# A change to a kernel

A Trainium2 kernel in raw Bass for eight cores. Each change is traced through the code before it is run; then its result is given, and at the end why.

## The inputs

From the reference program:

~~~python
D_MODEL = 4096
BATCH = 4
SEQ = 2048
DEPTH = 1
SGU_WIDTH = D_MODEL
SGU_GROUPS = 16
SGU_GROUP_DIM = SGU_WIDTH // SGU_GROUPS
CHUNK = 128
DIFF_HEADS = 16
DIFF_HEAD_DIM = D_MODEL // (2 * DIFF_HEADS)
DIFF_V_DIM = 2 * DIFF_HEAD_DIM
DIFF_QK_WIDTH = DIFF_HEADS * 2 * DIFF_HEAD_DIM
DIFF_WIDTH = DIFF_HEADS * DIFF_V_DIM
Q_BLOCK = 128
D_FF = 11008
CONV_WIDTH = 3
EPS = 1e-6
NEG_INF = -1e30
IN_SPLITS = (SGU_WIDTH, SGU_WIDTH, DIFF_QK_WIDTH, DIFF_QK_WIDTH, DIFF_WIDTH, SGU_WIDTH, DIFF_WIDTH)
IN_WIDTH = sum(IN_SPLITS)
kernel_name = "hybrid_sgu_diffattn_convffn_adaln"
def setup_inputs(seed: int = 0) -> dict:
    key = jax.random.key(seed)
    ks = jax.random.split(key, 24)
    L, D, F = DEPTH, D_MODEL, D_FF
    nrm = lambda k, shape, s: jax.random.normal(k, shape, jnp.float32) * s
    return {
        "x": nrm(ks[0], (BATCH, SEQ, D), 1.0),
        "c": nrm(ks[1], (BATCH, D), 1.0),
        "w_ada": nrm(ks[2], (L, D, 6 * D), 0.5 * D ** -0.5),
        "b_ada": nrm(ks[3], (L, 6 * D), 0.02),
        "norm1_g": 1.0 + nrm(ks[4], (L, D), 0.02),
        "norm2_g": 1.0 + nrm(ks[5], (L, D), 0.02),
        "w_in": nrm(ks[6], (L, D, IN_WIDTH), D ** -0.5),
        "sgu_norm_g": 1.0 + nrm(ks[7], (L, SGU_WIDTH), 0.02),
        "w_spatial": nrm(ks[8], (L, SGU_GROUPS, CHUNK, CHUNK), CHUNK ** -0.5),
        "b_spatial": 1.0 + nrm(ks[9], (L, SGU_GROUPS, CHUNK), 0.02),
        "q_norm_g": 1.0 + nrm(ks[10], (L, DIFF_HEAD_DIM), 0.02),
        "k_norm_g": 1.0 + nrm(ks[11], (L, DIFF_HEAD_DIM), 0.02),
        "lambda_q1": nrm(ks[12], (L, DIFF_HEAD_DIM), 0.1),
        "lambda_k1": nrm(ks[13], (L, DIFF_HEAD_DIM), 0.1),
        "lambda_q2": nrm(ks[14], (L, DIFF_HEAD_DIM), 0.1),
        "lambda_k2": nrm(ks[15], (L, DIFF_HEAD_DIM), 0.1),
        "subln_g": 1.0 + nrm(ks[16], (L, DIFF_V_DIM), 0.02),
        "w_out": nrm(ks[17], (L, D, D), D ** -0.5),
        "w_ff_up": nrm(ks[18], (L, D, 2 * F), D ** -0.5),
        "conv_w": nrm(ks[19], (L, CONV_WIDTH, 2 * F), CONV_WIDTH ** -0.5),
        "conv_b": nrm(ks[20], (L, 2 * F), 0.02),
        "w_ff_down": nrm(ks[21], (L, F, D), F ** -0.5),
    }
~~~

## The kernel

This version passes the check below. Parts that the changes do not touch are left out, as marked.

~~~python
import math
from contextlib import ExitStack
import numpy as np
import concourse.bass as bass
import concourse.mybir as mybir
from concourse.bass_utils import run_bass_kernel_spmd
F32 = mybir.dt.float32
BF16 = mybir.dt.bfloat16
I32 = mybir.dt.int32
AF = mybir.ActivationFunctionType
ALU = mybir.AluOpType
AX = mybir.AxisListType
EPS = 1e-6
NEG = -30000.0
M0 = 8.0
LAMBDA_INIT = 0.8 - 0.6 * math.exp(-0.3 * 0)
AW = 53208
class Role:
    def __init__(self, c, r):
        S = c.S
        self.r = r
        self.halo = 2 if r else 0
        self.tL = c.MA - 2 if r else 0
        self.tE = S if r else c.MA
        self.sp = (self.tL // 128) * 128
        self.nctx = self.tE
        self.nl = self.tE - self.tL
        self.nout = self.nl - self.halo
        self.lo = self.tL - self.sp
        self.nLh = self.nctx - self.sp
        self.nN = self.sp
        self.nkb = (self.nctx + 127) // 128
        self.chunks = list(range(self.sp // 128, self.nkb))
        self.kp = [min(128, self.nctx - 128 * b) for b in range(self.nkb)]
class Cfg:
    def __init__(self, D=4096, H=16, S=2048, F=11008, B=4, MA=1122):
        self.D, self.H, self.S, self.F, self.B, self.MA = D, H, S, F, B, MA
        self.FC = D // 128
        self.NB = S // 128
        self.FFC = F // 128
        assert D == 256 * H and F % 256 == 0
        self.roles = [Role(self, 0), Role(self, 1)]
        self.NLM = max(r.nl for r in self.roles)
        self.NOM = max(r.nout for r in self.roles)
        o = {}
        n = 0
        for name, w in [("cT", self.FC), ("bada", 6 * self.FC), ("n1g", self.FC), ("n2g", self.FC),
                        ("sgug", self.FC), ("qg", 1), ("kg", 1), ("lam", 4), ("subg", 2),
                        ("convw", 3 * 2 * self.FFC), ("convb", 2 * self.FFC), ("eps", 1),
                        ("bt", self.H * self.NB), ("tri", 128), ("idf", 128)]:
            o[name] = (n, w)
            n += w
        self.coff = o
        self.NCST = n
        self.narrow = [2.0 ** (-8.0 * (h + 1) / H) * 128 > 45.0 for h in range(H)]
class Sem:
    def __init__(self, h, name):
        self.h, self.name, self.count = h, name, 0
class Buf:
    __slots__ = ("name", "last_w", "readers")
    def __init__(self, name, after=()):
        self.name, self.last_w, self.readers = name, None, {}
        for b in after:
            for o in list(b.readers.values()) + ([b.last_w] if b.last_w is not None else []):
                key = ("dma", o.idx) if o.is_dma else o.eng
                p = self.readers.get(key)
                if p is None or p.idx < o.idx:
                    self.readers[key] = o
class Op:
    __slots__ = ("eng", "fns", "deps", "sem", "val", "needs_sig", "is_dma", "idx")
class SemPool:
    def __init__(self, nc, stack):
        self.nc, self.stack, self.h = nc, stack, []
    def get(self, i):
        while len(self.h) <= i:
            self.h.append(self.stack.enter_context(self.nc.semaphore(f"s{len(self.h)}")))
        return self.h[i]
class Prog:
    ENG = ("pe", "act", "dve", "pool", "sp")
    def __init__(self, pool):
        self.pool_ = pool
        self.nsem = 0
        self.q = {e: [] for e in self.ENG}
        self.nops = 0
    def sem(self, name):
        s = Sem(self.pool_.get(self.nsem), name + "_" + str(self.nsem))
        self.nsem += 1
        return s
    def op(self, eng, fns, reads=(), writes=(), dsem=None, deps=(), acc=False):
        if callable(fns):
            fns = [fns]
        o = Op()
        o.eng, o.fns, o.is_dma = eng, fns, dsem is not None
        o.sem = o.val = None
        o.needs_sig = False
        o.idx = self.nops
        self.nops += 1
        dd = {}
        for d in deps:
            if d is not None:
                dd[id(d)] = d
        for b in reads:
            if b.last_w is not None:
                dd[id(b.last_w)] = b.last_w
        for b in writes:
            if b.last_w is not None and not (acc and b.last_w.eng == eng and not b.last_w.is_dma):
                dd[id(b.last_w)] = b.last_w
            for r in b.readers.values():
                if not (r.eng == "pe" and eng == "pe" and not r.is_dma):
                    dd[id(r)] = r
        o.deps = list(dd.values())
        for d in o.deps:
            d.needs_sig = True
        key = ("dma", o.idx) if o.is_dma else eng
        for b in reads:
            b.readers[key] = o
        for b in writes:
            b.last_w = o
            b.readers = {}
        if o.is_dma:
            o.sem = dsem
            dsem.count += 16 * len(fns)
            o.val = dsem.count
            o.needs_sig = True
        self.q[eng].append(o)
        return o
# ... lines 127 to 161 left out
class Arena:
    def __init__(self, ap, start, end, after=()):
        self.ap, self.top, self.end, self.after = ap, start, end, list(after)
        self.bufs = []
    def alloc(self, shape, dt):
        n = 1
        for s in shape[1:]:
            n *= s
        words = n if dt == F32 else (n + 1) // 2
        off = self.top
        self.top += words
        assert self.top <= self.end, f"arena overflow {self.top} > {self.end}"
        v = self.ap[0:shape[0], off:off + words]
        if dt != F32:
            v = v.bitcast(dt)[:, 0:n]
        if len(shape) == 3:
            v = v.rearrange("p (a b) -> p a b", a=shape[1])
        elif len(shape) == 4:
            v = v.rearrange("p (a b c) -> p a b c", a=shape[1], b=shape[2])
        return v
    def buf(self, name):
        b = Buf(name, self.after)
        self.bufs.append(b)
        return b
    def fits(self, words):
        return self.top + words <= self.end
class Ring:
    def __init__(self, P, A, name, n, shape, dt, with_sem=True):
        self.v = [A.alloc(shape, dt) for _ in range(n)]
        self.b = [A.buf(f"{name}{i}") for i in range(n)]
        self.s = [P.sem(f"{name}{i}") for i in range(n)] if with_sem else None
        self.n, self.i = n, 0
    def next(self):
        k = self.i % self.n
        self.i += 1
        return k
def even(n, mx):
    k = (n + mx - 1) // mx
    out, t = [], 0
    for i in range(k):
        w = (n - t + (k - i) - 1) // (k - i)
        out.append((t, w))
        t += w
    return out
def emit(P, c, R, T):
    D, H, S, F, FC, NB, FFC = c.D, c.H, c.S, c.F, c.FC, c.NB, c.FFC
    nl, nout, halo, lo, nLh, nN, nctx = R.nl, R.nout, R.halo, R.lo, R.nLh, R.nN, R.nctx
    chunks, nkb, kpart, tL = R.chunks, R.nkb, R.kp, R.tL
    NCH = len(chunks)
    arena, pb = T.arena, T.pb
    Bpb = [Buf(f"pb{i}") for i in range(8)]
    fcv = lambda ap: ap.rearrange("(fc p) t -> p fc t", p=128)
    SCALE = 128.0 ** -0.5
    r0 = R.r == 0
    SW = 2700
    SA = Arena(arena, 0, SW)
# ... lines 218 to 223 left out
    rvA = SA.alloc([128, NCH], F32); BrvA = Buf("rvA")
    sst = SA.alloc([128, NCH], F32); sst2 = SA.alloc([128, NCH], F32)
    ssq = SA.alloc([128, NCH, D // 256], F32); Bssq = Buf("ssq")
    wsum = SA.alloc([128, 2 * FFC], F32); Bwsum = Buf("wsum")
    mskt = SA.alloc([128, 256], BF16); Bmsk = Buf("msk")
    cst = SA.alloc([128, c.NCST], F32); Bcst = Buf("cst")
    WW = max(FC * 128, 4096)
    HLW = max(FC * nLh // 2, 16384)
    W0 = SW
    HL0 = SW + 3 * WW
    Z0 = HL0 + HLW
    STG = 5440
    ZN1 = AW - STG
    assert nN * FC // 2 <= ZN1 - Z0
    def cc(name, i=0, w=1):
        o, _ = c.coff[name]
        return cst[:, o + i:o + i + w]
# ... lines 241 to 243 left out
    epsc = cc("eps")
    P.op("sp", [lambda e: e.dma_start(out=cst, in_=T.cst_d)], writes=[Bcst], dsem=P.sem("cst"))
    P.op("sp", [lambda e: e.dma_start(out=mskt, in_=T.msk_d)], writes=[Bmsk], dsem=P.sem("msk"))
    P.op("dve", lambda e: e.memset(ones_f, 1.0), writes=[Bones])
    P.op("dve", lambda e: e.memset(ones_b, 1.0), writes=[Bones])
    P.op("dve", lambda e: e.memset(ssq, 0.0), writes=[Bssq])
    P.op("act", lambda e: e.activation(out=csil, in_=cc("cT", 0, FC), func=AF.Silu), reads=[Bcst], writes=[Bsil])
    PW = 512 if r0 else 256
    NPW = D // PW
    wslot, wbufs, wsem = {}, {}, {}
    for k in range(3):
        wslot[k] = arena[:, W0 + k * WW:W0 + k * WW + FC * 128].bitcast(BF16).rearrange("p (a b) -> p a b", a=FC)
        wbufs[k] = [Buf(f"w{k}")]
        wsem[k] = P.sem(f"w{k}")
    if r0:
        for k, a, bb in (("A", W0, wbufs[0] + wbufs[1]), ("B", Z0, [Buf("wB")])):
            wslot[k] = arena[:, a:a + FC * 256].bitcast(BF16).rearrange("p (a b) -> p a b", a=FC)
            wbufs[k] = bb
            wsem[k] = P.sem(f"w{k}")
    class WStream:
        def __init__(self):
            self.specs, self.slots, self.issued, self.pos, self.enabled = [], [], 0, 0, {0, 1, 2, "A"}
        def add(self, w_ap, c0, slots, w=256):
            n = len(self.specs)
            self.specs.append((w_ap, c0, w))
            self.slots.append(slots[self.nadd % len(slots)])
            self.nadd += 1
            return n
        def prefetch(self):
            while self.issued < len(self.specs):
                j = self.issued
                k = self.slots[j]
                if k not in self.enabled:
                    return
                for q in self.slots[self.pos:j]:
                    if any(b in wbufs[k] for b in wbufs[q]):
                        return
                w_ap, c0, w = self.specs[j]
                src = w_ap.rearrange("(kc p) c -> p kc c", p=128)[:, :, c0:c0 + w]
                P.op("pool", lambda e, k=k, src=src: e.dma_start(out=wslot[k], in_=src), writes=wbufs[k], dsem=wsem[k])
                self.issued += 1
        def take(self, i, pos=None):
            self.pos = i if pos is None else pos
            self.prefetch()
            assert self.issued > i
            k = self.slots[i]
            return wslot[k], list(wbufs[k])
    WS = WStream()
    WS.nadd = 0
    OU, OVA, OQ, OK_, OVB, OGA, OGB = [i * D for i in range(7)]
    NPV = D // 256
    wid = {}
    wide = ("A", "B") if r0 else (0, 1, 2)
    for name, off in (("vA", OVA), ("u", OU), ("K", OK_), ("V", OVB)):
        for p in range(NPW):
            wid[name, p] = WS.add(T.w_in, off + p * PW, wide, PW)
    if r0:
        WS.nadd = 0
    for p in range(NPV):
        wid["Q", p] = WS.add(T.w_in, OQ + p * 256, (2, 0, 1) if r0 else (0, 1, 2))
    WS.nadd = 0
    for h in range(H):
        wid["gA", h] = WS.add(T.w_in, OGA + h * 256, (0, 1))
        wid["gB", h] = WS.add(T.w_in, OGB + h * 256, (0, 1))
    WS.nadd = 0
    for p in range(NPV):
        wid["o", p] = WS.add(T.w_out, p * 256, (0, 1) if r0 else (0, 1, 3))
    WS.nadd = 0
    for q in range(F // 256):
        wid["ug", q] = WS.add(T.w_up, q * 256, (0, 1, 3))
        wid["uv", q] = WS.add(T.w_up, F + q * 256, (0, 1, 3))
    wslot[3] = wslot[2]
    wbufs[3] = [Buf("w3")]
    wsem[3] = wsem[2]
    bg = []
    def bg_pop(n=1):
        for _ in range(n):
            if bg:
                bg.pop(0)()
    pending = []
    def flush_pending(full=False):
        for _ in range(len(pending)):
            pending.pop(0)()
        while full and pending:
            pending.pop(0)()
    rr = {}
    def rot(name, banks):
        k = rr.get(name, 0)
        rr[name] = k + 1
        return banks[k % len(banks)]
    hist = []
    def mm_group(psap, pairs, reads, bank):
        n = len(pairs)
        fns = [(lambda e, l=l, r=r, i=i: e.matmul(psap, lhsT=l, rhs=r, start=(i == 0), stop=(i == n - 1)))
               for i, (l, r) in enumerate(pairs)]
        o = P.op("pe", fns, reads=reads, writes=[Bpb[bank]], acc=True)
        hist.append(o)
        return o
    P.op("dve", lambda e: e.tensor_tensor(out=lp, in0=cc("lam", 0, 2), in1=cc("lam", 2, 2), op=ALU.mult), reads=[Bcst], writes=[Blam])
    P.op("pe", lambda e: e.matmul(pb[5][:, 0:2], lhsT=ones_f, rhs=lp, start=True, stop=True), reads=[Blam, Bones], writes=[Bpb[5]])
    P.op("act", lambda e: e.activation(out=le, in_=pb[5][:, 0:2], func=AF.Exp), reads=[Bpb[5]], writes=[Blam])
    P.op("dve", lambda e: e.tensor_tensor(out=lt, in0=le[:, 1:2], in1=le[:, 0:1], op=ALU.subtract), reads=[Blam], writes=[Blam])
    P.op("dve", lambda e: e.tensor_scalar_add(out=neglam, in0=lt, scalar1=-LAMBDA_INIT), reads=[Blam], writes=[Blam])
    P.op("dve", lambda e: e.tensor_scalar_mul(out=subc, in0=cc("subg", 0, 2), scalar1=1.0 - LAMBDA_INIT), reads=[Bcst], writes=[Blam])
    P.op("dve", lambda e: e.tensor_tensor(out=wsum, in0=cc("convw", 0, 2 * FFC), in1=cc("convw", 2 * FFC, 2 * FFC), op=ALU.add), reads=[Bcst], writes=[Bwsum])
    P.op("dve", lambda e: e.tensor_tensor(out=wsum, in0=wsum, in1=cc("convw", 4 * FFC, 2 * FFC), op=ALU.add), reads=[Bcst], writes=[Bwsum])
    GB = [0, 1, 2, 3, 7]
    PCS = [(0, FC // 2), (FC // 2, FC * 3 // 4), (FC * 3 // 4, FC)]
    piece = lambda fc: sum(fc >= z for a, z in PCS[:-1])
    hL = arena[:, HL0:HL0 + FC * nLh // 2].bitcast(BF16).rearrange("p (a b) -> p a b", a=FC)
    tilesL = even(nLh, 384)
    BhT = [[Buf(f"hL{i}{q}") for q in range(3)] for i in range(len(tilesL))]
    BhL = [b for x in BhT for b in x]
    hLr = lambda a, b, hs=(0, 1, 2): [BhT[i][q] for i, (t0, tw) in enumerate(tilesL) if t0 < b and t0 + tw > a for q in hs]
    Zn = Arena(arena, Z0, ZN1)
    Zs = Arena(arena, ZN1, AW)
    GW = min(2048, D // 2)
    ad0 = Ring(P, Zn, "ad0", 4, [128, GW], F32)
    acc0 = Ring(P, Zn, "acc0", 1, [128, GW], F32, with_sem=False)
    rsL = Zn.alloc([128, nLh], F32)
    BrsL = [Zn.buf(f"rsL{i}") for i in range(len(tilesL))]
    tilesN = even(nN, 384) if nN else []
    XW = max(w for _, w in tilesL + tilesN)
    xin = Ring(P, Zs, "xin", 10, [128, XW], F32)
    rsN = Zs.alloc([128, max(nN, 1)], F32)
    xuse, xnext = [], [0]
    def x_issue(upto):
        while xnext[0] <= min(upto, len(xuse) - 1):
            i = xnext[0]
            fc, a, tw = xuse[i]
            k = i % xin.n
            P.op("sp", lambda e, k=k, fc=fc, a=a, tw=tw: e.dma_start(out=xin.v[k][:, 0:tw], in_=T.xT[fc * 128:(fc + 1) * 128, a:a + tw]),
                 writes=[xin.b[k]], dsem=xin.s[k])
            xnext[0] += 1
    def x_take(i):
        x_issue(i + xin.n - 2)
        return i % xin.n
    BrsN = [Zs.buf(f"rsN{i}") for i in range(len(tilesN))]
    def ada_units(ring, acc, cols, paced=False, eng="dve"):
        units = []
        todo = [(c0, gw, kc) for c0, gw in cols for kc in range(FC)]
        state = {"issued": 0}
        prev = []
        def issue(upto):
            while state["issued"] <= min(upto, len(todo) - 1):
                c0, gw, kc = todo[state["issued"]]
                k = ring.next()
                P.op("sp", lambda e, k=k, c0=c0, kc=kc, gw=gw: e.dma_start(out=ring.v[k][:, 0:gw], in_=T.w_ada[kc * 128:(kc + 1) * 128, c0:c0 + gw]), writes=[ring.b[k]], dsem=ring.s[k],
                     deps=hist[-3:-2] if paced else ())
                state["issued"] += 1
        for i, (c0, gw, kc) in enumerate(todo):
            def unit(i=i, c0=c0, gw=gw, kc=kc):
                issue(i + ring.n - 1)
                k = i % ring.n
                if kc == 0:
                    acc.next()
                a = (acc.i - 1) % acc.n
                if kc == 0:
                    while prev:
                        prev.pop(0)()
                    P.op(eng, lambda e: e.tensor_scalar(out=acc.v[a][:, 0:gw], in0=ring.v[k][:, 0:gw], scalar1=csil[:, kc:kc + 1], scalar2=None, op0=ALU.mult),
                         reads=[ring.b[k], Bsil], writes=[acc.b[a]])
                else:
                    P.op(eng, lambda e: e.scalar_tensor_tensor(out=acc.v[a][:, 0:gw], in0=ring.v[k][:, 0:gw], scalar=csil[:, kc:kc + 1], in1=acc.v[a][:, 0:gw],
                                                                 op0=ALU.mult, op1=ALU.add), reads=[ring.b[k], Bsil], writes=[acc.b[a]])
                if kc == FC - 1:
                    def fin():
                        j0 = c0 // 128
                        P.op("pe", [(lambda e, l=l: e.matmul(pb[6][:, j0 + l:j0 + l + 1], lhsT=acc.v[a][:, l * 128:(l + 1) * 128], rhs=ones_f[:, 0:1],
                                                             start=True, stop=True)) for l in range(gw // 128)],
                             reads=[acc.b[a], Bones], writes=[Bpb[6]], acc=True)
                    prev.append(fin)
            units.append(unit)
            if kc == FC - 1:
                units.append(lambda: None)
        def last():
            while prev:
                prev.pop(0)()
        units.append(last)
        return units
    def rsqrt(eng_out, src, n, reads, writes):
        P.op("act", lambda e: e.activation(out=eng_out, in_=src, func=AF.Ln, bias=epsc, scale=1.0 / n), reads=reads + [Bcst], writes=writes)
        P.op("act", lambda e: e.activation(out=eng_out, in_=eng_out, func=AF.Exp, scale=-0.5), writes=writes)
    late = []
    def stat_units(rs, Brs, tiles, t00):
        units = []
        for ti, (t0, tw) in enumerate(tiles):
            for fc in range(FC):
                def unit(ti=ti, t0=t0, tw=tw, fc=fc, ix=len(xuse)):
                    k = x_take(ix)
                    if fc == 0:
                        P.op("act", lambda e: e.activation(out=rs[:, t0:t0 + tw], in_=xin.v[k][:, 0:tw], func=AF.Square), reads=[xin.b[k]], writes=[Brs[ti]])
                    else:
                        P.op("act", lambda e: e.activation(out=xin.v[k][:, 0:tw], in_=xin.v[k][:, 0:tw], func=AF.Square), writes=[xin.b[k]])
                        P.op("pool", lambda e: e.tensor_tensor(out=rs[:, t0:t0 + tw], in0=rs[:, t0:t0 + tw], in1=xin.v[k][:, 0:tw], op=ALU.add),
                             reads=[xin.b[k]], writes=[Brs[ti]])
                units.append(unit)
                xuse.append((fc, t00 + t0, tw))
            def fin(ti=ti, t0=t0, tw=tw):
                bk = rot("st", [4, 5])
                P.op("pe", lambda e: e.matmul(pb[bk][:, 0:tw], lhsT=ones_f, rhs=rs[:, t0:t0 + tw], start=True, stop=True),
                     reads=[Brs[ti], Bones], writes=[Bpb[bk]])
                rsqrt(rs[:, t0:t0 + tw], pb[bk][:, 0:tw], D, [Bpb[bk]], [Brs[ti]])
            late.append((len(units) + 2, fin))
            if ti == len(tiles) - 1:
                units += [lambda: None, lambda: None]
            while late and (late[0][0] <= len(units) or ti == len(tiles) - 1):
                n, f = late.pop(0)
                units.insert(min(n, len(units)), f)
        return units
    def fill_units(hv, Bh, rs, Brs, tiles, t00, fcs):
        units = []
        hold = []
        for ti, (t0, tw) in enumerate(tiles):
            for fc in fcs:
                def unit(ti=ti, t0=t0, tw=tw, fc=fc, ix=len(xuse)):
                    k = x_take(ix)
                    xv = xin.v[k][:, 0:tw]
                    P.op("dve", lambda e: e.scalar_tensor_tensor(out=xv, in0=xv, scalar=s1c[:, fc:fc + 1], in1=rs[:, t0:t0 + tw], op0=ALU.mult, op1=ALU.mult),
                         reads=[Brs[ti], Bmod[piece(fc)]], writes=[xin.b[k]])
                    while hold:
                        hold.pop(0)()
                    hold.append(lambda: P.op("act", lambda e: e.activation(out=hv[:, fc, t0:t0 + tw], in_=xv, func=AF.Identity, bias=shift1(fc), scale=1.0),
                                             reads=[xin.b[k], Bmod[piece(fc)]], writes=[Bh[ti][piece(fc)]], acc=True))
                units.append(unit)
                xuse.append((fc, t00 + t0, tw))
            def flush():
                while hold:
                    hold.pop(0)()
            units.append(flush)
        return units
    def interleave(ua, us, z=None):
        na, ns = len(ua), len(us)
        z = z or na
        for i in range(na):
            ua[i]()
            for q in us[min(i, z) * ns // z:min(i + 1, z) * ns // z]:
                q()
    def pcols(a, z):
        w = (z - a) * 128
        return [(off + a * 128 + g, min(GW, w)) for off in (D, 0) for g in range(0, w, min(GW, w))]
    hcols = [pcols(a, z) for a, z in PCS]
    ua = ada_units(ad0, acc0, sum(hcols, []))
    cuts = [0] + [sum(len(c) for c in hcols[:i + 1]) * (FC + 1) + 1 for i in range(2)] + [len(ua)]
    us = stat_units(rsL, BrsL, tilesL, R.sp)
    uf = [fill_units(hL, BhT, rsL, BrsL, tilesL, R.sp, range(a, z)) for a, z in PCS]
    def mod1(q):
        a, z = PCS[q]
        P.op("dve", lambda e: e.tensor_tensor(out=modT[:, a:z], in0=pb[6][:, a:z], in1=cc("bada", a, z - a), op=ALU.add),
             reads=[Bpb[6], Bcst], writes=[Bmod[q]])
        P.op("dve", lambda e: e.tensor_tensor(out=modT[:, FC + a:FC + z], in0=pb[6][:, FC + a:FC + z], in1=cc("bada", FC + a, z - a), op=ALU.add),
             reads=[Bpb[6], Bcst], writes=[Bmod[q]], acc=True)
        P.op("dve", lambda e: e.scalar_tensor_tensor(out=s1c[:, a:z], in0=modT[:, FC + a:FC + z], scalar=1.0, in1=cc("n1g", a, z - a),
                                                     op0=ALU.add, op1=ALU.mult), reads=[Bcst], writes=[Bmod[q]])
    PB0 = [0, 1, 2, 3, 7, 4]
    NH = min(6, NCH)
    KH = PCS[1][1]
    def first_part(ci):
        wv, wb = WS.take(wid["vA", 0])
        b = chunks[ci]
        t0, M, bk = b * 128 - R.sp, kpart[b], PB0[ci]
        P.op("pe", [(lambda e, kc=kc: e.matmul(pb[bk][0:M, 0:PW], lhsT=hL[:, kc, t0:t0 + M], rhs=wv[:, kc, :], start=(kc == 0), stop=False)) for kc in range(KH)],
             reads=wb + hLr(t0, t0 + M, (0, 1)), writes=[Bpb[bk]], acc=True)
    interleave(ua[:cuts[1]], us, cuts[1] - 1)
    mod1(0)
    WS.prefetch()
    interleave(ua[cuts[1]:cuts[2]], uf[0])
    mod1(1)
    u3 = ua[cuts[2]:]
    n3 = len(u3) * 3 // 5
    interleave(u3[:n3], uf[1])
    n4 = len(u3) - n3
    for i, u in enumerate(u3[n3:]):
        u()
        for ci in range(i * NH // n4, (i + 1) * NH // n4):
            first_part(ci)
    if r0:
        wbufs["B"][0] = Buf("wB", ad0.b)
        WS.enabled.add("B")
        WS.prefetch()
    mod1(2)
    for u in uf[2]:
        u()
    ZnA = Arena(arena, Z0, ZN1, Zn.bufs)
    if nN:
        hN = ZnA.alloc([128, FC, nN], BF16)
        BhN = [ZnA.buf(f"hN{i}") for i in range(len(tilesN))]
        bg += stat_units(rsN, BrsN, tilesN, 0) + fill_units(hN, [[b, b, b] for b in BhN], rsN, BrsN, tilesN, 0, range(FC))
    def hblk(b):
        t0 = b * 128
        if t0 < R.sp:
            return hN, t0, [BhN[i] for i, (a, w) in enumerate(tilesN) if a < t0 + 128 and a + w > t0]
        return hL, t0 - R.sp, hLr(t0 - R.sp, t0 - R.sp + 128)
    DW = {}
    def store(key, out, in_, b, sem, eng="sp"):
        DW.setdefault(key, []).append(P.op(eng, lambda e: e.dma_start(out=out, in_=in_), reads=[b], dsem=sem))
    adW = min(1024 if r0 else 512, D)
    adcols = [(g, adW) for g in range(2 * D, 6 * D, adW)]
    if r0:
        ZnT = Arena(arena, ZN1 - 4 * adW - 4 * PW // 2, ZN1, Zn.bufs)
        stgA = Ring(P, ZnT, "stgA", 3, [128, PW], BF16)
        ad1 = Ring(P, ZnT, "ad1", 4, [128, adW], F32)
    else:
        stgA = Ring(P, Zs, "stgA", 3, [128, PW], BF16)
    junkA = ZnT if r0 else Zs
    junk = junkA.alloc([128, PW], BF16)
    Bjunk = junkA.buf("junk")
    def proj_arena():
        A = Arena(arena, ZN1, AW, Zs.bufs)
        acc1 = Ring(P, A, "acc1", 1, [128, adW], F32, with_sem=False)
        ad = ad1 if r0 else Ring(P, A, "ad1", 4, [128, adW], F32)
        bg.extend(ada_units(ad, acc1, adcols, True))
        stg = Ring(P, A, "stg", 3, [128, 512], BF16)
        sqb = Ring(P, A, "sqb", 2, [128, 512], BF16, with_sem=False)
        rq = Ring(P, A, "rq", 2 if r0 else 3, [128, 512], F32, with_sem=False)
        return A, stg, sqb, rq
    nl_tiles = even(nl, 512)
    HP = PW // 256
    slow = 1.0 if r0 else 0.4
    cols = {"u": 2 * NPV * nl * slow, "K": 2 * NPV * nctx, "V": NPW * nkb * PW, "Q": 2 * NPV * nl * slow}
    if r0:
        cols["vA"] = (NPW - 1) * NCH * PW
    tot = sum(cols.values())
    bgc = [0, 0, 0]
    def bg_pace(w):
        bgc[0] += w
        want = int(bgc[0] * bgc[1] * 1.05 / tot) + 1
        while bgc[2] < want and bg:
            bg_pop()
            bgc[2] += 1
# ... lines 574 to 577 left out
    for p in range(NPW):
        wv, wb = WS.take(wid["vA", p])
        for ci, b in enumerate(chunks):
            hv, t0, Bh = hblk(b)
            M = kpart[b]
            if p == 0 and ci < NH:
                bk = PB0[ci]
                P.op("pe", [(lambda e, kc=kc, t0=t0, M=M, bk=bk, hv=hv, wv=wv: e.matmul(pb[bk][0:M, 0:PW], lhsT=hv[:, kc, t0:t0 + M], rhs=wv[:, kc, :], start=False, stop=(kc == FC - 1)))
                            for kc in range(KH, FC)], reads=wb + Bh, writes=[Bpb[bk]], acc=True)
            else:
                bk = rot("g", GB)
                mm_group(pb[bk][0:M, 0:PW], [(hv[:, kc, t0:t0 + M], wv[:, kc, :]) for kc in range(FC)], wb + Bh, bk)
            k = stgA.next()
            sv = stgA.v[k][0:M, :]
            P.op("act", lambda e, sv=sv, bk=bk, M=M: e.activation(out=sv, in_=pb[bk][0:M, 0:PW], func=AF.Gelu), reads=[Bpb[bk]], writes=[stgA.b[k]])
            P.op("act", lambda e, sv=sv, ci=ci, p=p, M=M: e.activation(out=junk[0:M, 0:PW], in_=sv, func=AF.Square, accum_out=ssq[0:M, ci, p:p + 1]),
                 reads=[stgA.b[k]], writes=[Bjunk, Bssq])
            for q in range(HP):
                DW.setdefault(("vA", p * HP + q), [])
            o = P.op("act", lambda e, ci=ci, p=p, M=M, sv=sv: e.dma_start(out=T.vA_s[ci * 128:ci * 128 + M, p * PW:(p + 1) * PW], in_=sv), reads=[stgA.b[k]], dsem=stgA.s[k])
            for q in range(HP):
                DW["vA", p * HP + q].append(o)
# ... lines 600 to 604 left out
    if not r0:
        while bg:
            bg_pop()
    P.op("dve", lambda e: e.tensor_reduce(out=sst, in_=ssq, axis=AX.X, op=ALU.add), reads=[Bssq], writes=[BrvA])
    P.op("act", lambda e: e.activation(out=sst2, in_=sst, func=AF.Sqrt, bias=epsc, scale=1.0 / D), reads=[BrvA, Bcst], writes=[BrvA])
    P.op("dve", lambda e: e.reciprocal(out=rvA, in_=sst2), reads=[BrvA], writes=[BrvA])
    if not r0:
        Zs2, stg, sqb, rq = proj_arena()
        bgc[1] = len(bg)
    for p in range(NPW):
        wv, wb = WS.take(wid["u", p])
        for l in range(2 * HP):
            g = 2 * HP * p + l
            for (t0, tw) in nl_tiles:
                bk = rot("g", GB)
                mm_group(pb[bk][:, 0:tw], [(wv[:, kc, l * 128:(l + 1) * 128], hL[:, kc, lo + t0:lo + t0 + tw]) for kc in range(FC)],
                         wb + hLr(lo + t0, lo + t0 + tw), bk)
                k = stg.next()
                P.op("act", lambda e, k=k, bk=bk, tw=tw: e.activation(out=stg.v[k][:, 0:tw], in_=pb[bk][:, 0:tw], func=AF.Gelu), reads=[Bpb[bk]], writes=[stg.b[k]])
                store(("u", g // 2), T.uT_s[g * 128:(g + 1) * 128, t0:t0 + tw], stg.v[k][:, 0:tw], stg.b[k], stg.s[k], "act")
                bg_pace(tw * slow)
    def epi_qk(key, gname, bk, tw, dst):
        a = sqb.next()
        P.op("act", lambda e: e.activation(out=sqb.v[a][:, 0:tw], in_=pb[bk][:, 0:tw], func=AF.Square), reads=[Bpb[bk]], writes=[sqb.b[a]])
        def rest():
            xb = rot("st", [4, 5])
            P.op("pe", lambda e: e.matmul(pb[xb][:, 0:tw], lhsT=ones_b, rhs=sqb.v[a][:, 0:tw], start=True, stop=True),
                 reads=[sqb.b[a], Bones], writes=[Bpb[xb]])
            r = rq.next()
            rsqrt(rq.v[r][:, 0:tw], pb[xb][:, 0:tw], 128, [Bpb[xb]], [rq.b[r]])
            k = stg.next()
            P.op("dve", lambda e: e.scalar_tensor_tensor(out=stg.v[k][:, 0:tw], in0=pb[bk][:, 0:tw], scalar=cc(gname), in1=rq.v[r][:, 0:tw],
                                                         op0=ALU.mult, op1=ALU.mult), reads=[Bpb[bk], rq.b[r], Bcst], writes=[stg.b[k]])
            pending.append(lambda: store(key, dst, stg.v[k][:, 0:tw], stg.b[k], stg.s[k], "act"))
        pending.append(rest)
    for p in range(NPW):
        wv, wb = WS.take(wid["K", p])
        for l in range(2 * HP):
            g = 2 * HP * p + l
# ... lines 644 to 651 left out
    for p in range(NPW):
        wv, wb = WS.take(wid["V", p])
        for b in range(nkb):
            hv, t0, Bh = hblk(b)
            M = kpart[b]
# ... lines 657 to 668 left out
    def halloc(shape, dt, name):
        n = 1
        for s in shape[1:]:
            n *= s
        w = n if dt == F32 else (n + 1) // 2
        for A in fit:
            if A.fits(w):
                return A.alloc(shape, dt), A.buf(name)
        assert False, ("no room", name, w, [(A.top, A.end) for A in fit])
    def halloc2(n, shape, dt, name):
        z = [halloc(shape, dt, f"{name}{i}") for i in range(n)]
        return [a for a, _ in z], [b for _, b in z]
    fit[:] = [ZnH]
    VST = 260
# ... lines 683 to 698 left out
    def load_kvq(h):
        k = h % 2
        P.op("sp", [lambda e: e.dma_start(out=hk[k], in_=hrow(T.kT_s, h)[:, :, 0:nctx])], writes=[Bhk[k]], dsem=s_hk[k], deps=DW["K", h])
        P.op("sp", [lambda e: e.dma_start(out=hq[k], in_=hrow(T.qT_s, h)[:, :, 0:nl])], writes=[Bhq[k]], dsem=s_hq[k], deps=DW["Q", h])
        fns = [lambda e: e.dma_start(out=hv_[k][:, 0:nfull, 0:256], in_=T.vB_s[0:nfull * 128, :].rearrange("(kb p) c -> p kb c", p=128)[:, :, h * 256:(h + 1) * 256])]
        if nfull < nkb:
            fns.append(lambda e: e.dma_start(out=hv_[k][0:kpart[-1], nfull, 0:256], in_=T.vB_s[nfull * 128:nctx, h * 256:(h + 1) * 256]))
        P.op("sp", fns, writes=[Bhv[k]], dsem=s_hv[k], deps=DW["V", h])
    def load_sgu(h):
        P.op("sp", [lambda e: e.dma_start(out=hu, in_=hrow(T.uT_s, h)[:, :, 0:nl])], writes=[Bhu], dsem=s_hu, deps=DW["u", h])
        fns = [lambda e: e.dma_start(out=hva[:, 0:nfA, :], in_=T.vA_s[0:nfA * 128, :].rearrange("(kb p) c -> p kb c", p=128)[:, :, h * 256:(h + 1) * 256])]
        if nfA < NCH:
            fns.append(lambda e: e.dma_start(out=hva[0:kpart[-1], nfA, :], in_=T.vA_s[nfA * 128:nfA * 128 + kpart[-1], h * 256:(h + 1) * 256]))
        P.op("sp", fns, writes=[Bhva], dsem=s_hva, deps=DW["vA", h])
        P.op("sp", [lambda e: e.dma_start(out=hws, in_=T.ws_d[h]), lambda e: e.dma_start(out=hbs, in_=T.bs_d[h])],
             writes=[Bhws, Bhbs], dsem=s_hws)
# ... lines 715 to 734 left out
    W3H.after = list(wbufs[2])
# ... lines 736 to 738 left out
        ZnH.after = ZnH.after + ZnT.bufs
# ... lines 740 to 767 left out
    def nx(name, n):
        k = cnt[name] % n
        cnt[name] += 1
        return k
    def qk(h, q0, q1, kb):
# ... lines 773 to 775 left out
        W = q1 - qs
# ... lines 777 to 791 left out
        for a, z, ix in segs:
# ... lines 793 to 811 left out
    def attn_epi(h, b, a, z):
        M = z - a
# ... lines 814 to 826 left out
    def tail(h):
        k = h % 2
        out = []
        def t0_():
            P.op("act", lambda e: e.activation(out=srh[k], in_=sqh[k], func=AF.Sqrt, bias=epsc, scale=1.0 / 256), reads=[Bsqh[k], Bcst], writes=[Bsrh[k]])
            P.op("dve", lambda e: e.reciprocal(out=srh[k], in_=srh[k]), writes=[Bsrh[k]])
            P.op("dve", lambda e: e.tensor_tensor(out=wsm, in0=hws, in1=cc("tri", 0, 128), op=ALU.mult), reads=[Bhws, Bcst], writes=[Bwsm])
            for ci in range(NCH):
                P.op("dve", lambda e, ci=ci: e.tensor_scalar_mul(out=wsj[ci], in0=wsm, scalar1=rvA[:, ci:ci + 1]), reads=[Bwsm, BrvA], writes=[Bwsj[ci]])
        out.append(t0_)
        for (q0, q1) in qtiles:
            def sc(q0=q0, q1=q1):
                for b in range(q0 // 128, (q1 + 127) // 128):
                    j, M = k * nblk + b - b0, min(q1, b * 128 + 128) - max(q0, b * 128)
                    P.op("dve", lambda e, j=j, M=M, b=b: e.tensor_scalar_mul(out=ob[j][0:M, :], in0=ob[j][0:M, :], scalar1=srh[k][0:M, b - b0:b - b0 + 1]),
                         reads=[Bsrh[k]], writes=[Bob[j]])
# ... lines 843 to 886 left out
        for (q0, q1) in qtiles:
            def tr(q0=q0, q1=q1):
                W = q1 - q0
# ... lines 890 to 912 left out
    CK = 8 if FC % 8 == 0 else FC
# ... lines 914 to 941 left out
    def load_y(h):
        b = Buf(f"yT{h}", BhL)
        ByT[h] = b
        P.op("sp", [lambda e: e.dma_start(out=yT[:, 2 * h:2 * h + 2, :], in_=hrow(T.yT_s, h)[:, :, 0:nl])], writes=[b], dsem=P.sem(f"yT{h}"), deps=DW["y", h])
# ... lines 946 to 981 left out
    OB = [2, 3, 4, 5, 6, 7, 0, 1]
    og = [(p, l, ti) for p in range(NPV) for l in range(2) for ti in range(len(nl_tiles))]
    NF = min(6, len(og), 4 * len(nl_tiles))
    obank = {}
    def out_mm(i, c0, c1):
        p, l, ti = og[i]
        t0, tw = nl_tiles[ti]
        wv, wb = WS.take(wid["o", p], wid["o", 0] if i < NF else None)
        if c0 == 0:
            obank[i] = rot("o", OB)
        bk = obank[i]
        P.op("pe", [(lambda e, kc=kc: e.matmul(pb[bk][:, 0:tw], lhsT=wv[:, kc, l * 128:(l + 1) * 128], rhs=yT[:, kc, t0:t0 + tw],
                                               start=(kc == 0), stop=(kc == FC - 1))) for kc in range(c0, c1)],
             reads=wb + [b for b in ByT[c0 // 2:(c1 + 1) // 2]], writes=[Bpb[bk]], acc=True)
        return bk
# ... lines 997 to 1005 left out
    assert all(b is not None for b in ByT)
    hb = Zn.bufs + Zs2.bufs + ZnH.bufs + ZsH.bufs + (ZnT.bufs if r0 else [])
    A3 = Arena(arena, W0 + 2 * WW, W0 + 3 * WW, W3H.bufs + wbufs[2])
    AZ = Arena(arena, Z0, AW, hb)
# ... lines 1010 to 1013 left out
        wbufs[3] = [Buf("w3o", A3.after)]
# ... lines 1015 to 1022 left out
    def xo_load(i):
        if i >= len(og):
            return
        p, l, ti = og[i]
        t0, tw = nl_tiles[ti]
        k = i % 3
        cg = 2 * p + l
        P.op("sp", lambda e: e.dma_start(out=xo[k][:, 0:tw], in_=T.xT[cg * 128:(cg + 1) * 128, tL + t0:tL + t0 + tw]), writes=[Bxo[k]], dsem=s_xo[k])
# ... lines 1031 to 1033 left out
        t0, tw = nl_tiles[ti]
# ... lines 1035 to 1048 left out
    for i, (p, l, ti) in enumerate(og):
        out_group(i, p, l, ti)
    P.op("dve", lambda e: e.tensor_copy(out=h2[:, :, nl:nl + 1], in_=modT[:, 3 * FC:4 * FC].rearrange("p (a b) -> p a b", b=1)), reads=[Bmod[-1]], writes=[Bh2[-1]])
    AH = Arena(arena, HL0, Z0, ByT + BhL)
    NA = nout + 2
# ... lines 1054 to 1061 left out
    for (t0, tw) in nl_tiles:
# ... lines 1063 to 1068 left out
        wbufs[3] = [Buf("w3u", A3.bufs)]
        WS.enabled.add(3)
    cw = lambda jj, ch: cc("convw", jj * 2 * FFC + ch)
    ut = even(nl + 1, 512)
    def conv(src, dst, Bs, Bd, ch, i):
        P.op("dve", lambda e: e.tensor_scalar(out=dst, in0=src[:, 0:nout], scalar1=cw(0, ch), scalar2=cbp[:, i:i + 1], op0=ALU.mult, op1=ALU.add),
             reads=[Bs, Bcst, Bcbp[i]], writes=[Bd])
        P.op("dve", lambda e: e.scalar_tensor_tensor(out=dst, in0=src[:, 1:nout + 1], scalar=cw(1, ch), in1=dst, op0=ALU.mult, op1=ALU.add),
             reads=[Bs, Bcst], writes=[Bd])
        P.op("dve", lambda e: e.scalar_tensor_tensor(out=dst, in0=src[:, 2:nout + 2], scalar=cw(2, ch), in1=dst, op0=ALU.mult, op1=ALU.add),
             reads=[Bs, Bcst], writes=[Bd])
    aw = nout // 2
    acts, Bact = {}, {}
    outs = []
    def act_load(a, kc, m, af, eng="sp"):
        v = arena[:, a:a + m * aw].bitcast(BF16).rearrange("p (a b) -> p a b", a=m)
        b = Buf(f"act{kc}", af)
        P.op(eng, [lambda e: e.dma_start(out=v, in_=T.actT_s.rearrange("(kc p) t -> p kc t", p=128)[:, kc:kc + m, 0:nout])],
             writes=[b], dsem=P.sem(f"ac{kc}"), deps=[o for j in range(kc, kc + m) for o in DW["act", j]])
        for j in range(m):
            acts[kc + j] = v[:, j, :]
            Bact[kc + j] = b
# ... lines 1091 to 1124 left out
    DS = Arena(arena, 6 * FC, SW, Sbufs)
    xd = Ring(P, DS, "xd", 3, [128, tdm], F32)
    KG = 4
    DWS = Arena(arena, W0 + 2 * WW, W0 + 3 * WW, wbufs[3])
# ... lines 1129 to 1141 left out
    def wd_issue(upto):
        while dis[0] <= min(upto, len(dspec) - 1):
            cg, k0 = dspec[dis[0]]
            k = dis[0] % wd.n
            m = min(KG, FFC - k0)
            src = T.w_down.rearrange("(kc p) c -> p kc c", p=128)[:, k0:k0 + m, cg * 256:(cg + 1) * 256]
            P.op("pool", lambda e, k=k, m=m, src=src: e.dma_start(out=wd.v[k][:, 0:m, :], in_=src), writes=[wd.b[k]], dsem=wd.s[k])
            dis[0] += 1
# ... lines 1150 to 1163 left out
    def xd_load(i):
        if i >= len(ev):
            return
        cg, l, ti = ev[i]
        t0, tw = td[ti]
        r = (2 * cg + l) * 128
        k = i % xd.n
        P.op("act", lambda e: e.dma_start(out=xd.v[k][:, 0:tw], in_=T.x1T_s[r:r + 128, halo + t0:halo + t0 + tw]), writes=[xd.b[k]], dsem=xd.s[k], deps=DW["x1"])
# ... lines 1172 to 1213 left out
def build(c):
    D, H, S, F = c.D, c.H, c.S, c.F
    nc = bass.Bass("TRN2", target_bir_lowering=False)
    T = Tens()
    dt_in = lambda n, s, d=F32: nc.dram_tensor(n, s, d, kind="ExternalInput").ap()
    scr = lambda n, s, d=BF16: nc.dram_tensor(n, s, d, kind="Internal").ap()
    T.role = dt_in("role", [1, 16], I32)
    T.xT = dt_in("xT", [D, S])
    T.cst_d = dt_in("cst", [128, c.NCST])
    T.msk_d = dt_in("msk", [128, 256], BF16)
    T.ws_d = dt_in("ws", [H, 128, 128])
    T.bs_d = dt_in("bs", [H, 128, 128])
    T.w_ada = dt_in("w_ada", [D, 6 * D])
    T.w_in = dt_in("w_in", [D, 7 * D])
    T.w_out = dt_in("w_out", [D, D])
    T.w_up = dt_in("w_up", [D, 2 * F])
    T.w_down = dt_in("w_down", [F, D])
    T.outT = nc.dram_tensor("outT", [D, c.NOM], F32, kind="ExternalOutput").ap()
    T.kT_s = scr("kT_s", [D, S]); T.vB_s = scr("vB_s", [S, D]); T.qT_s = scr("qT_s", [D, c.NLM])
    T.uT_s = scr("uT_s", [D, c.NLM]); T.vA_s = scr("vA_s", [S, D]); T.yT_s = scr("yT_s", [D, c.NLM])
    T.x1T_s = scr("x1T_s", [D, c.NLM], F32); T.actT_s = scr("actT_s", [F, c.NOM])
    with ExitStack() as st:
        T.arena = st.enter_context(nc.sbuf_tensor("arena", [128, AW], F32))[:, :]
        T.pb = [st.enter_context(nc.psum_tensor(f"pb{i}", [128, 512], F32)) for i in range(8)]
        pool = SemPool(nc, st)
        s_role = st.enter_context(nc.semaphore("s_role"))
        rt = T.arena[0:1, 0:16].bitcast(I32)
        progs = []
        for R in c.roles:
            P = Prog(pool)
            emit(P, c, R, T)
            progs.append(P)
        def both(eng, e):
            e.wait_ge(s_role, 16)
            r = e.value_load(rt[0:1, 0:1])
            with e.If(r > 0):
                progs[1].replay(eng, e)
            with e.Else():
                progs[0].replay(eng, e)
        with nc.Block() as block:
            @block.tensor
            def _(e):
                both("pe", e)
            @block.scalar
            def _(e):
                both("act", e)
            @block.vector
            def _(e):
                both("dve", e)
            @block.gpsimd
            def _(e):
                both("pool", e)
            @block.sync
            def _(e):
                e.dma_start(out=rt, in_=T.role).then_inc(s_role, 16)
                both("sp", e)
    return nc
def host_inputs(c, inp, core):
    b, half = core // 2, core % 2
    D, H = c.D, c.H
    f32 = np.float32
    xT = np.ascontiguousarray(inp["x"][b].T)
    colT = lambda v: np.ascontiguousarray(np.asarray(v, f32).reshape(-1, 128).T)
    cst = np.zeros((128, c.NCST), f32)
    def put(name, arr):
        o, w = c.coff[name]
        arr = np.asarray(arr, f32)
        assert arr.shape == (128, w), (name, arr.shape, w)
        cst[:, o:o + w] = arr
# ... lines 1283 to 1307 left out
    bs = np.asarray(inp["b_spatial"][0], f32)
# ... lines 1309 to 1316 left out
def assemble(c, results):
    out = np.zeros((c.B, c.S, c.D), np.float32)
    for core, r in enumerate(results):
        b, half = core // 2, core % 2
        if half:
            out[b, c.MA:, :] = r["outT"][:, 0:c.S - c.MA].T
        else:
            out[b, 0:c.MA, :] = r["outT"][:, 0:c.MA].T
    return out
_NC_CACHE = {}
def kernel(**inputs):
    c = Cfg()
    inp = {k: np.asarray(v) for k, v in inputs.items()}
    if "nc" not in _NC_CACHE:
        _NC_CACHE["nc"] = build(c)
    nc = _NC_CACHE["nc"]
    in_maps = [host_inputs(c, inp, core) for core in range(8)]
    res = run_bass_kernel_spmd(nc, in_maps, core_ids=list(range(8)))
    return assemble(c, res.results)
~~~

## The check

Each version is built for the chip and then run in the instruction-level simulator with its race detector on. The run must end, and the outputs must be finite and agree with the reference within bounds. A version can fail by a data race, a semaphore race, a deadlock, NaN or inf, wrong values, a read of memory that it has not written, or a refusal by the build. The simulator fills memory that was never written with NaN and refuses most reads of bytes that still belong to an earlier tile.

## Change 1, to the kernel above

~~~diff
--- before.py
+++ after.py
@@ -352,7 +352,11 @@
     piece = lambda fc: sum(fc >= z for a, z in PCS[:-1])
     hL = arena[:, HL0:HL0 + FC * nLh // 2].bitcast(BF16).rearrange("p (a b) -> p a b", a=FC)
     tilesL = even(nLh, 384)
-    BhT = [[Buf(f"hL{i}{q}") for q in range(3)] for i in range(len(tilesL))]
+    RA = FC // 4
+    resb = [[Buf(f"xr{j}{i}") for i in range(len(tilesL))] for j in range(RA)]
+    resv = [arena[:, HL0 + (FC // 2) * nLh // 2 + j * nLh:HL0 + (FC // 2) * nLh // 2 + (j + 1) * nLh] for j in range(RA)]
+    resh = sum(resb, [])
+    BhT = [[Buf(f"hL{i}{q}", resh if q else []) for q in range(3)] for i in range(len(tilesL))]
     BhL = [b for x in BhT for b in x]
     hLr = lambda a, b, hs=(0, 1, 2): [BhT[i][q] for i, (t0, tw) in enumerate(tilesL) if t0 < b and t0 + tw > a for q in hs]
     Zn = Arena(arena, Z0, ZN1)
@@ -362,6 +366,13 @@
     acc0 = Ring(P, Zn, "acc0", 1, [128, GW], F32, with_sem=False)
     rsL = Zn.alloc([128, nLh], F32)
     BrsL = [Zn.buf(f"rsL{i}") for i in range(len(tilesL))]
+    W2 = Arena(arena, W0 + 2 * WW, W0 + 3 * WW)
+    for A in (W2, Zn):
+        while len(resv) < FC // 2 and A.fits(nLh):
+            resv.append(A.alloc([128, nLh], F32))
+            resb.append([A.buf(f"xr{len(resb)}{i}") for i in range(len(tilesL))])
+    NRES = len(resv)
+    wbufs[2][0] = Buf("w2", W2.bufs)
     tilesN = even(nN, 384) if nN else []
     XW = max(w for _, w in tilesL + tilesN)
     xin = Ring(P, Zs, "xin", 10, [128, XW], F32)
@@ -370,10 +381,10 @@
     def x_issue(upto):
         while xnext[0] <= min(upto, len(xuse) - 1):
             i = xnext[0]
-            fc, a, tw = xuse[i]
+            fc, a, tw, dst, db = xuse[i]
             k = i % xin.n
-            P.op("sp", lambda e, k=k, fc=fc, a=a, tw=tw: e.dma_start(out=xin.v[k][:, 0:tw], in_=T.xT[fc * 128:(fc + 1) * 128, a:a + tw]),
-                 writes=[xin.b[k]], dsem=xin.s[k])
+            P.op("sp", lambda e, k=k, fc=fc, a=a, tw=tw, dst=dst: e.dma_start(out=xin.v[k][:, 0:tw] if dst is None else dst, in_=T.xT[fc * 128:(fc + 1) * 128, a:a + tw]),
+                 writes=[xin.b[k]] + db, dsem=xin.s[k])
             xnext[0] += 1
     def x_take(i):
         x_issue(i + xin.n - 2)
@@ -425,20 +436,23 @@
         P.op("act", lambda e: e.activation(out=eng_out, in_=src, func=AF.Ln, bias=epsc, scale=1.0 / n), reads=reads + [Bcst], writes=writes)
         P.op("act", lambda e: e.activation(out=eng_out, in_=eng_out, func=AF.Exp, scale=-0.5), writes=writes)
     late = []
-    def stat_units(rs, Brs, tiles, t00):
+    def stat_units(rs, Brs, tiles, t00, keep=0):
         units = []
         for ti, (t0, tw) in enumerate(tiles):
             for fc in range(FC):
-                def unit(ti=ti, t0=t0, tw=tw, fc=fc, ix=len(xuse)):
+                res = resv[fc][:, t0:t0 + tw] if fc < keep else None
+                rb = [resb[fc][ti]] if fc < keep else []
+                def unit(ti=ti, t0=t0, tw=tw, fc=fc, ix=len(xuse), res=res, rb=rb):
                     k = x_take(ix)
+                    src = xin.v[k][:, 0:tw] if res is None else res
                     if fc == 0:
-                        P.op("act", lambda e: e.activation(out=rs[:, t0:t0 + tw], in_=xin.v[k][:, 0:tw], func=AF.Square), reads=[xin.b[k]], writes=[Brs[ti]])
+                        P.op("act", lambda e: e.activation(out=rs[:, t0:t0 + tw], in_=src, func=AF.Square), reads=[xin.b[k]] + rb, writes=[Brs[ti]])
                     else:
-                        P.op("act", lambda e: e.activation(out=xin.v[k][:, 0:tw], in_=xin.v[k][:, 0:tw], func=AF.Square), writes=[xin.b[k]])
+                        P.op("act", lambda e: e.activation(out=xin.v[k][:, 0:tw], in_=src, func=AF.Square), reads=rb, writes=[xin.b[k]])
                         P.op("pool", lambda e: e.tensor_tensor(out=rs[:, t0:t0 + tw], in0=rs[:, t0:t0 + tw], in1=xin.v[k][:, 0:tw], op=ALU.add),
                              reads=[xin.b[k]], writes=[Brs[ti]])
                 units.append(unit)
-                xuse.append((fc, t00 + t0, tw))
+                xuse.append((fc, t00 + t0, tw, res, rb))
             def fin(ti=ti, t0=t0, tw=tw):
                 bk = rot("st", [4, 5])
                 P.op("pe", lambda e: e.matmul(pb[bk][:, 0:tw], lhsT=ones_f, rhs=rs[:, t0:t0 + tw], start=True, stop=True),
@@ -451,22 +465,27 @@
                 n, f = late.pop(0)
                 units.insert(min(n, len(units)), f)
         return units
-    def fill_units(hv, Bh, rs, Brs, tiles, t00, fcs):
+    def fill_units(hv, Bh, rs, Brs, tiles, t00, fcs, keep=0):
         units = []
         hold = []
         for ti, (t0, tw) in enumerate(tiles):
             for fc in fcs:
                 def unit(ti=ti, t0=t0, tw=tw, fc=fc, ix=len(xuse)):
-                    k = x_take(ix)
-                    xv = xin.v[k][:, 0:tw]
+                    if fc < keep:
+                        x_issue(ix + xin.n - 2)
+                        xv, xb = resv[fc][:, t0:t0 + tw], resb[fc][ti]
+                    else:
+                        k = x_take(ix)
+                        xv, xb = xin.v[k][:, 0:tw], xin.b[k]
                     P.op("dve", lambda e: e.scalar_tensor_tensor(out=xv, in0=xv, scalar=s1c[:, fc:fc + 1], in1=rs[:, t0:t0 + tw], op0=ALU.mult, op1=ALU.mult),
-                         reads=[Brs[ti], Bmod[piece(fc)]], writes=[xin.b[k]])
+                         reads=[Brs[ti], Bmod[piece(fc)]], writes=[xb])
                     while hold:
                         hold.pop(0)()
                     hold.append(lambda: P.op("act", lambda e: e.activation(out=hv[:, fc, t0:t0 + tw], in_=xv, func=AF.Identity, bias=shift1(fc), scale=1.0),
-                                             reads=[xin.b[k], Bmod[piece(fc)]], writes=[Bh[ti][piece(fc)]], acc=True))
+                                             reads=[xb, Bmod[piece(fc)]], writes=[Bh[ti][piece(fc)]], acc=True))
                 units.append(unit)
-                xuse.append((fc, t00 + t0, tw))
+                if fc >= keep:
+                    xuse.append((fc, t00 + t0, tw, None, []))
             def flush():
                 while hold:
                     hold.pop(0)()
@@ -485,8 +504,8 @@
     hcols = [pcols(a, z) for a, z in PCS]
     ua = ada_units(ad0, acc0, sum(hcols, []))
     cuts = [0] + [sum(len(c) for c in hcols[:i + 1]) * (FC + 1) + 1 for i in range(2)] + [len(ua)]
-    us = stat_units(rsL, BrsL, tilesL, R.sp)
-    uf = [fill_units(hL, BhT, rsL, BrsL, tilesL, R.sp, range(a, z)) for a, z in PCS]
+    us = stat_units(rsL, BrsL, tilesL, R.sp, NRES)
+    uf = [fill_units(hL, BhT, rsL, BrsL, tilesL, R.sp, range(a, z), NRES) for a, z in PCS]
     def mod1(q):
         a, z = PCS[q]
         P.op("dve", lambda e: e.tensor_tensor(out=modT[:, a:z], in0=pb[6][:, a:z], in1=cc("bada", a, z - a), op=ALU.add),
~~~

### Trace

1. The diff, hunk by hunk.
 a. `BhT`: adds `RA`, `resb`, `resv` (views in the upper part of `hL`) and `resh`; pieces 1 and 2 of `BhT` become `Buf(..., resh)`.
 b. After `rsL`: a new arena `W2` over weight slot 2. More `resv`/`resb` come from `W2` and `Zn`. `NRES` is set, and `wbufs[2][0] = Buf("w2", W2.bufs)`.
 c. `x_issue`: `xuse` entries become 5-tuples; the DMA writes `dst` or the xin slot, and also the bufs in `db`.
 d. `stat_units`: with `keep`, Square reads the resident view and writes `rs` or the xin slot.
 e. `fill_units`: with `keep`, the DVE multiply runs in place on the resident view, and no xin load is queued.
 f. The calls pass `NRES`.

2. Sizes. FC = 32, `W0` = 2700, `WW` = 4096, `HL0` = 14988, `ZN1` = 47768.
 Role 0: nLh = 1122, `Z0` = 14988 + 17952 = 32940.
 Role 1: sp = 1024, nLh = 1024, nN = 1024, `Z0` = 31372.
 Eight residents lie in `hL`, from 8·nLh to 16·nLh words past `HL0`, exactly rows fc 16 to 31.
 `W2` (10892 to 14988, 4096 words): role 0 takes 3 (3366 words), role 1 takes 4 (exactly 4096).
 `Zn` already holds 4·2048 + 2048 + nLh words. Role 0: top 44302, 3466 left, 3 residents, `NRES` = 14. Role 1: top 42636, 5132 left, 4 more needed, `NRES` = 16. `fits` guards every allocation, so no overflow assertion fires.

3. Is the xin ring still consistent? At use `ix`, `x_issue(ix + 8)` reuses the slot of use `ix - 2`, whose consumers were already emitted. For a resident entry the DMA writes `dst` while claiming `xin.b[k]` and `rb`. Square then waits on that DMA, through `xin.b[k]` and `rb`; for fc > 0 it writes `xin.v[k]`, and Pool adds it. Resident fill units append nothing to `xuse`, so their `ix` is that of the next queued load; `x_issue` issues each entry once. The names `xv` and `xb` are locals of each `unit` call, so the held lambda binds correctly. Nothing is wrong in this part.

4. Are the in-place operands legal? `scalar_tensor_tensor` reads fp32 SBUF views with both inputs starting at partition 0 and writes the same view exactly, as it did on xin. These are legal.

5. Do pieces 1 and 2 of `hL` wait for the residents beneath them? `Buf.__init__` copies `b.readers.values()` and `b.last_w` when it is constructed. At the `BhT` line no operation on `resh` has been emitted, so every `readers` is `{}` and every `last_w` is `None`. The `after` argument therefore contributes nothing.
 What else orders them? All residents have fc < 16, so they are consumed in `uf[0]`. The last touch of each is the ACT Identity read, which depends on the DVE multiply. The overwriters in `uf[1]` and `uf[2]` are ACT activations too, later on the same queue. The Trainium skill gives ScalarE a strict FIFO queue, so only an ACT read followed by an ACT write remains without a semaphore of its own. Whether the detector objects to that pair is not shown; it is a weak point, not the finding.

6. Does weight slot 2 wait for the residents in `W2`? `wbufs[2][0] = Buf("w2", W2.bufs)` is constructed at setup, before any x DMA is emitted. Its snapshot is empty for the same reason. The list object is mutated in place, so `WStream` sees this empty `w2` buf.

7. When is slot 2 first written in role 1? `wide = (0, 1, 2)`, so the vA specs 0, 1, 2 take slots 0, 1, 2, all in `enabled`. The first `WS.prefetch()` stands after `mod1(0)` and before `interleave(ua[cuts[1]:cuts[2]], uf[0])`, with pos = 0.
 j = 0: slot 0 is issued.
 j = 1: slot 1 is compared with `wbufs[0]`, shares nothing, and is issued.
 j = 2: slot 2 shares nothing with slots 0 and 1, and is issued.
 j = 3: slot 0 is found in `slots[0:3]`, so the loop returns.
 So `P.op("pool", ... dma_start(out=wslot[2]...), writes=wbufs[2])` is emitted before any unit of `uf[0]`. It covers 4096 words from 10892, all four role-1 `W2` residents, `resv[8]` to `resv[11]`.

8. Who still needs those bytes? In role 1 `uf[0]` covers fc 0 to 15 for every tile of `tilesL`. At fc = 8 the unit does `xv, xb = resv[8][:, t0:t0+tw], resb[8][ti]`, and DVE multiplies in place; ACT then reads. The DVE op depends on `resb[8][ti]` (x DMA, Square reader), `Brs[ti]` and `Bmod[0]`. None of these is the weight DMA, and the weight DMA has no dependency on `resb`.

9. Could some indirect order close it? The Pool queue places the weight DMA after the stat adds, each of which waited for its Square and so for its x DMA. That orders the weight DMA after the stat use of the residents. The later `uf[0]` accesses get no edge either way: DVE never waits on `wsem[2]` there, and Pool waits for no DVE fill operation. The first wait on slot 2 is the PE matmul of vA p = 2, much later. The DMA writes and the DVE read-writes on 10892 to 14988 are thus unordered. Program order even favours the weights landing first, so the bf16 weight bits would be taken as x for fc 8 to 11.

10. Role 0 for comparison: `wide = ("A", "B")`. Spec 0 goes to "A" (slots 0 and 1), and spec 1 to "B", not yet enabled, so `prefetch` stops. Slot 2 is first used for Q, long after `uf[0]`. "B" is remade as `Buf("wB", ad0.b)` after those operations were emitted and covers only the `ad0` words; the `Zn` residents lie above. `ZnA` and `ZnT` take `Zn.bufs` late, so they carry real readers. Role 0 has no such collision.

11. Weighing. Role 1 runs on every odd core. The overlap of step 7 with step 8 exists on every schedule, since no semaphore connects the two sides; with the detector on, it should be reported before the outputs are compared. Wrong values would be the consequence behind it. No wait cycle, no space refusal and no unwritten read appears. The ACT-only overlap of step 5 ranks second. The forecast is a data race between the slot 2 weight DMA and the DVE/ACT fill of `resv[8..11]`.

Verdict before the run: it fails with a data race (chance of passing: 3 in 100).

### Result

The version failed with a data race.

~~~text
RaceCondition: Single-core race (core 0)
READ(arena) without proper synchronization with prior op WRITE(arena) that updates s4 to 16, but this READ only waited on s4 >= 0. The prior op is SDMA packets on SWDGE queue 0 (qPoolDynamic) engines 0,1,2,3,4,5,6,7,8,9,10,11,12,13,14,15 (#2 on engine 0).
Prior Instruction I-145661 :  PL DMACopy out=[dt.bfloat16@arena_set+21784:[[106416, 128], [256, 32], [1, 256]]] in=[dt.float32@w_in_set+4608:[[28672, 128], [3670016, 32], [1, 256]]] queue=qPoolDynamic mode=Copy oob_is_err=True cce_op=AluOpType.bypass single_packet=False ant_dge_precooked=False  update:S[s4]+=16
Current Instruction I-127099 : DVE TensorScalarPtr out=[dt.float32@arena_set+10892:[[53208, 128], [1, 342]]] in=[dt.float32@arena_set+10892:[[53208, 128], [1, 342]], dt.float32@arena_set+200:[[53208, 128], [1, 1]], dt.float32@arena_set+41612:[[53208, 128], [1, 342]]] op0=AluOpType.mult reverse0=False op1=AluOpType.mult reverse1=False apply_transpose=False is_tensor_scalar_addr=False is_scalar_tensor_tensor=True is_tensor_tensor_scan=False negate_second_output=False  update:S[s95]++1
~~~

## Trying a fix

Steps 6 to 9 found it. The write through s4 is the load of `wid["vA", 2]` (column 4608) at bf16 offset 21784, word 10892; the DVE read of 342 columns there is the `resv[8]` multiply. The snapshot must follow `uf[0]`, and so must the load. Step 5's empty `resh` snapshot is the same slip.

~~~diff
--- before.py
+++ after.py
@@ -263,5 +263,5 @@
     class WStream:
         def __init__(self):
-            self.specs, self.slots, self.issued, self.pos, self.enabled = [], [], 0, 0, {0, 1, 2, "A"}
+            self.specs, self.slots, self.issued, self.pos, self.enabled = [], [], 0, 0, {0, 1, "A"}
         def add(self, w_ap, c0, slots, w=256):
             n = len(self.specs)
@@ -357,5 +357,5 @@
     resv = [arena[:, HL0 + (FC // 2) * nLh // 2 + j * nLh:HL0 + (FC // 2) * nLh // 2 + (j + 1) * nLh] for j in range(RA)]
     resh = sum(resb, [])
-    BhT = [[Buf(f"hL{i}{q}", resh if q else []) for q in range(3)] for i in range(len(tilesL))]
+    BhT = [[Buf(f"hL{i}{q}") for q in range(3)] for i in range(len(tilesL))]
     BhL = [b for x in BhT for b in x]
     hLr = lambda a, b, hs=(0, 1, 2): [BhT[i][q] for i, (t0, tw) in enumerate(tilesL) if t0 < b and t0 + tw > a for q in hs]
@@ -373,5 +373,4 @@
             resb.append([A.buf(f"xr{len(resb)}{i}") for i in range(len(tilesL))])
     NRES = len(resv)
-    wbufs[2][0] = Buf("w2", W2.bufs)
     tilesN = even(nN, 384) if nN else []
     XW = max(w for _, w in tilesL + tilesN)
@@ -528,4 +527,9 @@
     WS.prefetch()
     interleave(ua[cuts[1]:cuts[2]], uf[0])
+    for b in sum([x[1:] for x in BhT], []):
+        b.readers.update(Buf("xr", resh).readers)
+    wbufs[2][0] = Buf("w2", W2.bufs)
+    WS.enabled.add(2)
+    WS.prefetch()
     mod1(1)
     u3 = ua[cuts[2]:]
~~~

`NRES` is at most 16, so `uf[0]` contains every resident's last use. The slot 2 load then waits for the last DVE and ACT operations there, and pieces 1 and 2 of `hL` inherit the same pair. `BhL` keeps its objects, and no space total changes. Pool now waits for DVE and ACT, but only for operations emitted earlier, so no cycle forms. The remaining risk is the unprinted replay, or an x-load semaphore fault that the first report hid. Chance of passing: 85 in 100.

The patched version passed the check.

The run confirms that the patched version passes the check; it was not run on a chip. The patch cures the fault: the snapshots are taken after `uf[0]` is emitted, and slot 2 is loaded only afterwards. It gives up the overlap of the role 1 slot 2 load with `uf[0]`, which those residents forbid. The `readers.update` hunk for `hL` was not tested alone, so its need is not proven. What pieces 1 and 2 of `hL` inherit is not the very pair of operations that the slot 2 load waits for: `resh` was summed before `W2` and `Zn` added to `resb`, so it gives the last DVE and ACT operations on the eight residents in `hL` only.

## Why change 1 failed

The deciding rule is in the code: `Buf.__init__` copies `b.readers` and `b.last_w` as they stand when it runs, so a `Buf` built before its predecessors' operations are emitted carries no order from them. The slot 2 load was itself emitted before `uf[0]`, so a later snapshot alone could not have held the fill's operations. In the kernel before the change x stayed in `xin`, so slot 2 held no data that its first weights could overwrite.

A chip could compute wrong values: the Trainium skill's architecture overview calls unsynchronised access to one memory a real hazard, and weight bits could be multiplied as x (not run).

The trace in hindsight. The forecast before the first run was right. Step 7 decided it, with steps 6 and 8, and all three hold: the empty snapshot, the first prefetch reaching slot 2, and the in-place DVE multiply without an edge.

Step 9's claim that Pool queue order puts the weight DMA after the stat adds rests partly on `replay`, which is left out. That weights would land first was not shown by the run.

Step 5's doubt, ACT read then ACT write in `hL`, is not settled by these results. The failing run reported the slot 2 pair only, and the patched version gives the `hL` pair real edges through `b.readers.update(Buf("xr", resh).readers)`.

To carry over. When a change places new data in memory that another buffer will later reuse and hands dependencies over through a constructor that copies readers and last writer, check that the constructor runs after the new users have been emitted and before the first prefetch into that memory.
